# A change to a kernel

A Trainium2 kernel in raw Bass. Each change is traced through the code before it is run; then its result is given, and at the end why.

## The inputs

From the reference program:

~~~python
D_MODEL = 1024
BATCH = 1
SEQ = 1024
DEPTH = 1
N_MIXERS = 4
EPS = 1e-6
LN_EPS = 1e-5
CHUNK = 128
D_FF = 4 * D_MODEL
GM_WIDTH = 2 * D_MODEL
GM_GROUPS = 8
GM_GDIM = GM_WIDTH // GM_GROUPS
S5_WIDTH = D_MODEL
S5_GROUP = 16
S5_GROUPS = S5_WIDTH // S5_GROUP
S5_STATE = 64
S5_DT_MIN = 1e-3
S5_DT_MAX = 1e-1
RET_HEADS = max(4, D_MODEL // 256)
RET_DK = D_MODEL // RET_HEADS
RET_DV = 2 * RET_DK
RET_QD = RET_HEADS * RET_DK
RET_VD = RET_HEADS * RET_DV
ROPE_BASE = 10000.0
SC_WIDTH = D_MODEL
CONV_WIDTH = 3
kernel_name = "interleaved_hybrid_gmlp_s5_retnet_shortconv"
~~~

The reference program's inputs, by name, type and shape:

~~~text
x: float32 [1, 1024, 1024]
norm1_g: float32 [1, 1024]
norm2_g: float32 [1, 1024]
mlp_w1: float32 [1, 1024, 4096]
mlp_w2: float32 [1, 4096, 1024]
final_g: float32 [1024]
a_w_in: float32 [1, 1024, 4096]
a_ln_g: float32 [1, 2048]
a_ws: float32 [1, 8, 128, 128]
a_bs: float32 [1, 8, 128]
a_w_out: float32 [1, 2048, 1024]
b_w_in: float32 [0, 1024, 1024]
b_log_dt: float32 [0, 64]
b_a_re: float32 [0, 64, 64]
b_a_im: float32 [0, 64, 64]
b_b_re: float32 [0, 64, 64, 16]
b_b_im: float32 [0, 64, 64, 16]
b_c_re: float32 [0, 64, 16, 64]
b_c_im: float32 [0, 64, 16, 64]
b_d: float32 [0, 1024]
b_w_glu: float32 [0, 1024, 2048]
c_w_in: float32 [0, 1024, 6144]
c_gn_g: float32 [0, 2048]
c_w_out: float32 [0, 2048, 1024]
d_w_in: float32 [0, 1024, 3072]
d_conv_w: float32 [0, 3, 1, 1024]
d_w_out: float32 [0, 1024, 1024]
~~~

## The kernel

This version passes the check below. Lines that stand in the diff are not repeated here, as marked.

~~~python
from contextlib import ExitStack
import concourse.bass as bass
from concourse import mybir
F32 = mybir.dt.float32
F32R = mybir.dt.float32r
ALU = mybir.AluOpType
ACT = mybir.ActivationFunctionType
P = 128
T = 1024
D = 1024
W = 2 * D
F = 4 * D
GROUPS = 8
NB = 512
MT = T // P
KT = D // P
JT = W // P
HALF = T // NB
BANKS = 8
JB = NB // P
RING = 4
AHEAD = RING - 1
PAIRS = 4
SCRATCH = 4
EPS = 1e-6
LN_EPS = 1e-5
G_V, G_U, G_OUT, G_MLP = 0, W // NB, 2 * W // NB, 2 * W // NB + 2 * D // NB
MLP_BLOCKS = F // (8 * P)
N_GROUPS = G_MLP + 4 * MLP_BLOCKS
TILES = 8 * N_GROUPS
FILL_X = 1
FILL_V = FILL_X + 2 * KT
FILL_WS = FILL_V + 8 * 4
FILL_U = FILL_WS + 2
FILL_OUT = FILL_U + 16 * 4
FILL_MLP = FILL_OUT + 16 * 2
AR_V = 2 * KT
AR_U = AR_V + 8 * 4
AR_OUT = AR_U + 8 * 4
AR_MLP = AR_OUT + 8 * 2
DR_X = 1
DR_V = DR_X + 2 * KT
DR_U = DR_V + 2
DR_OUT = DR_U + 8 * 4
DR_MLP = DR_OUT + 16 * 2
GATE_CREDIT = 8
def phys(k):
    return (k + KT // 2) % KT
def begun(tile):
    return tile + 1
def ds(start, size):
    return bass.ds(start, size)
def trunk(nc, x, norm1_g, norm2_g, mlp_w1, mlp_w2, final_g, a_w_in, a_ln_g, a_ws, a_bs, a_w_out, out):
    x_v = x.rearrange("a (m p) d -> p (a m) d", p=P)
    out_v = out.rearrange("a (m p) d -> p (a m) d", p=P)
    w_in_v = a_w_in.rearrange("a (k p) c -> p (a k) c", p=P)
    w_out_v = a_w_out.rearrange("a (e p) c -> p (a e) c", p=P)
    w1_v = mlp_w1.rearrange("a (k p) c -> p (a k) c", p=P)
    w2_v = mlp_w2.rearrange("a (f p) c -> p (a f) c", p=P)
    ws_v = a_ws.rearrange("a g t s -> t (a g) s")
    with ExitStack() as ctx:
        def sb(name, shape, dt=F32):
            return ctx.enter_context(nc.sbuf_tensor(name, shape, dt))
        def sem(name):
            return ctx.enter_context(nc.semaphore(name))
        ps = ctx.enter_context(nc.psum_tensor("banks", [P, BANKS, NB], F32))
        raw = sb("raw_weights", [P, PAIRS, 2, NB])
        w_high = sb("w_high", [P, RING, NB], F32R)
        w_low = sb("w_low", [P, RING, NB], F32R)
        act_high = sb("act_high", [P, KT, T], F32R)
        act_low = sb("act_low", [P, KT, T], F32R)
        rows = sb("rows", [P, MT, D])
        vn = rows[:, 0:MT // 2, :].rearrange("p (a c) (b j e) -> p (a c b) j e", c=1, b=2, j=JB)
        u = rows[:, MT // 2:MT, :]
        scratch = sb("scratch", [P, SCRATCH, NB])
        ws_nat = scratch[:, 0:2, :].rearrange("p a (g s) -> p (a g) s", s=P)
        ws_t = sb("ws_t", [P, GROUPS, P])
        bias = sb("bias", [P, GROUPS, P])
        final_b = ws_t.ap().rearrange("p g s -> p (g s)")
        ident = sb("ident", [P, P])
        gain_rows = sb("gain_rows", [2 * KT + JT, P])
        gains = sb("gains", [P, 2 * KT + JT])
        g1, g2, ln_g = gains[:, 0:KT], gains[:, KT:2 * KT], gains[:, 2 * KT:]
        x_sq = sb("x_sq", [P, MT])
        x_ms = sb("x_ms", [P, MT])
        x_rms = sb("x_rms", [P, MT])
        x_rstd = sb("x_rstd", [P, MT])
        ln_stats = sb("ln_stats", [P, MT, W // NB, 6])
        ln_mv = sb("ln_mv", [P, MT, 2])
        ln_ve = sb("ln_ve", [P, MT])
        ln_std = sb("ln_std", [P, MT])
        ln_rstd = sb("ln_rstd", [P, MT])
# ... lines 93 to 99 stand in the diff
        with nc.sbuf_tensor("v_then_gated", [P, JT, MT, P], F32) as v:
            pass
# ... lines 102 to 107 stand in the diff
        ws_landed = sem("ws_landed")
        bias_landed = sem("bias_landed")
        x_again = sem("x_again")
        final_landed = sem("final_landed")
        out_stored = sem("out_stored")
        w_high_done = sem("w_high_done")
        w_low_done = sem("w_low_done")
        tile_begun = sem("tile_begun")
        bank_full = sem("bank_full")
        act_read = sem("act_read")
        dve_read = sem("dve_read")
        ident_zero = sem("ident_zero")
        ident_done = sem("ident_done")
        ws_masked = sem("ws_masked")
        x_squared = sem("x_squared")
        x_meaned = sem("x_meaned")
        x_rooted = sem("x_rooted")
        x_inverted = sem("x_inverted")
        x_scaled = sem("x_scaled")
        ln_counted = sem("ln_counted")
        ln_step = sem("ln_step")
        ln_rooted = sem("ln_rooted")
        vn_done = sem("vn_done")
        gate_done = sem("gate_done")
        g_high_done = sem("g_high_done")
        g_low_done = sem("g_low_done")
        y_squared = sem("y_squared")
        y_step = sem("y_step")
        squared_done = sem("squared_done")
        hid_high_done = sem("hid_high_done")
        hid_low_done = sem("hid_low_done")
        o_half = sem("o_half")
        o_squared = sem("o_squared")
        o_meaned = sem("o_meaned")
        o_rooted = sem("o_rooted")
        o_inverted = sem("o_inverted")
        o_done = sem("o_done")
# ... lines 145 to 168 stand in the diff
                        sp.dma_start(final_b, final_g.rearrange("(a d) -> a d", a=1).to_broadcast([P, D]))\
                          .then_inc(final_landed, 16)
# ... lines 171 to 180 stand in the diff
            sp.wait_ge(out_stored, 16 * MT)
        @block.gpsimd
        def _(pool):
            nc.gpsimd.memset(ident[:, :], 0.0).then_inc(ident_zero, 1)
            pool.wait_ge(ident_zero, 1)
            nc.gpsimd.affine_select(out=ident[:, :], in_=ident[:, :], compare_op=ALU.not_equal, fill=1.0,
                                    base=0, pattern=[[-1, P]], channel_multiplier=1).then_inc(ident_done, 1)
            pool.wait_ge(ws_landed, 16)
# ... lines 189 to 198 stand in the diff
                for k in range(AHEAD, AHEAD + 8):
                    split_low(g * 8 + k, k % 8)
            with pool.Fori(0, 4) as b:
                for k in range(AHEAD, AHEAD + 8):
                    split_low(b * 8 + (8 * G_U + k), k % 8)
                for i in range(BANKS):
                    pool.wait_ge(dve_read, b * 8 + (DR_U + i + 1))
                    nc.gpsimd.tensor_tensor(gated[:, ds(b * JB + i // 2, 1), NB * (i % 2):NB * (i % 2 + 1)],
# ... lines 207 to 217 stand in the diff
            act.dma_start(gain_rows[KT:2 * KT, :], norm2_g.rearrange("a (k p) -> (a k) p", p=P))\
               .then_inc(gains_landed, 16)
            act.dma_start(gain_rows[2 * KT:, :], a_ln_g.rearrange("a (k p) -> (a k) p", p=P)).then_inc(gains_landed, 16)
# ... lines 221 to 231 stand in the diff
                        between(k - AHEAD)
# ... lines 233 to 257 stand in the diff
                                     ACT.Gelu_apprx_tanh).then_inc(act_read, 1)
            act.wait_ge(x_squared, MT)
            split_high_group(0, range(AHEAD + 1, AHEAD + 8))
            for m in range(MT):
                gelu_v(0, m)
            with act.Fori(1, G_U) as n:
                split_high_group(n)
                for m in range(MT):
                    gelu_v(n, m)
            act.wait_ge(ln_step, MT + 1)
            nc.scalar.activation(ln_std[:, :], ln_ve[:, :], ACT.Sqrt).then_inc(ln_rooted, 1)
            with act.Fori(0, 4) as b:
                split_high_group(b + G_U)
                for i in range(BANKS):
                    act.wait_ge(bank_full, b * 16 + (FILL_U + i + 1))
                    act.wait_ge(gate_done, b * 8 + (i + 1))
                    nc.scalar.activation(u[:, i // 2, NB * (i % 2):NB * (i % 2 + 1)], ps[:, i, :],
                                         ACT.Gelu_apprx_tanh).then_inc(act_read, 1)
            def g_high(t):
                e = t % JT
                if t < JT:
                    act.wait_ge(gate_done, GATE_CREDIT + 2 * e + 2)
                if t >= RING:
                    act.wait_ge(tile_begun, begun(8 * G_OUT + t - RING + 1))
                nc.scalar.activation(act_high[:, t % RING, :], gated[:, e, :], ACT.Copy).then_inc(g_high_done, 1)
            def y_high(n, i):
                k = phys(n * JB + i % JB)
                act.wait_ge(bank_full, FILL_OUT + 16 * n + 8 + i + 1)
                nc.scalar.activation(act_high[:, k, NB * (i // JB):NB * (i // JB + 1)], ps[:, i, :], ACT.Copy,
                                     scale=g2[:, n * JB + i % JB:n * JB + i % JB + 1]).then_inc(act_read, 1)
            for t in range(AHEAD):
                g_high(t)
            for n in range(2):
                for eh in range(2):
                    def ahead(k):
                        t = JT * n + 8 * eh + k + AHEAD
                        if t < 2 * JT:
                            g_high(t)
                    split_high_group(G_OUT + 2 * n + eh, between=ahead)
                for i in range(BANKS):
                    y_high(n, i)
            for m in range(MT):
                nc.scalar.activation(gated[:, m, :], rows[:, m, :], ACT.Square,
                                     accum_out=y_sq[:, m:m + 1]).then_inc(y_squared, 1)
            def square(count, i):
                act.wait_ge(act_read, count + (AR_MLP + i + 1))
                nc.scalar.activation(scratch[:, i % SCRATCH], scratch[:, i % SCRATCH], ACT.Square)\
                  .then_inc(squared_done, 1)
            def mlp_block(b, last):
                with act.Fori(0, 2) as s:
                    split_high_group(b * 4 + s + G_MLP)
                    for i in range(BANKS):
                        act.wait_ge(bank_full, b * 32 + s * 8 + (FILL_MLP + i + 1))
                        act.wait_ge(hid_low_done, b * 16 + s * 8 + (i + 1))
                        nc.scalar.activation(scratch[:, i % SCRATCH], ps[:, i, :], ACT.Relu).then_inc(act_read, 1)
                        if i:
# ... lines 314 to 321 stand in the diff
            with act.Fori(0, MLP_BLOCKS - 1) as b:
# ... lines 323 to 331 stand in the diff
        def _(dve):
# ... lines 333 to 345 stand in the diff
                nc.vector.scalar_tensor_tensor(
# ... lines 347 to 361 stand in the diff
                    nc.vector.bn_stats(ln_stats[:, m, ds(n, 1), :], v[:, ds(n * JB, JB), m, :])\
                      .then_inc(ln_counted, 1)
            for i in range(2):
                dve.wait_ge(bank_full, FILL_WS + i + 1)
                nc.vector.tensor_copy(ws_t[:, 4 * i:4 * i + 4, :],
                                      ps[:, 6 + i, :].rearrange("p (g s) -> p g s", s=P)).then_inc(dve_read, 1)
            dve.wait_ge(ln_counted, MT * (W // NB))
            for m in range(MT):
                nc.vector.bn_aggr(ln_mv[:, m, :], ln_stats[:, m, :, :].rearrange("p a b -> p (a b)"))\
                  .then_inc(ln_step, 1)
            dve.wait_ge(ln_step, MT)
            nc.vector.tensor_scalar(ln_ve[:, :], ln_mv[:, :, 1], LN_EPS, None, ALU.add).then_inc(ln_step, 1)
            dve.wait_ge(ln_rooted, 1)
# ... lines 375 to 381 stand in the diff
                                            ln_rstd[:, m:m + 1], ALU.subtract, ALU.mult).then_inc(vn_done, 1)
                for i in range(BANKS):
                    dve.wait_ge(bank_full, b * 16 + (FILL_U + 8 + i + 1))
                    dve.wait_ge(gate_done, b * 8 + (GATE_CREDIT + i + 1 - SCRATCH))
                    nc.vector.scalar_tensor_tensor(
                        out=scratch[:, i % SCRATCH, :].rearrange("p (c t) -> p c t", t=P),
                        in0=ps[:, i, :].rearrange("p (c t) -> p c t", t=P),
# ... lines 389 to 400 stand in the diff
                    g_low(t)
                if n == 0:
                    dve.wait_ge(x_again, 16)
                for m in range(MT):
                    dve.wait_ge(bank_full, FILL_OUT + 16 * n + m + 1)
                    nc.vector.tensor_tensor(rows[:, m, n * NB:(n + 1) * NB], ps[:, m, :],
                                            rows[:, m, n * NB:(n + 1) * NB], ALU.add).then_inc(dve_read, 1)
                for i in range(BANKS):
                    kk = n * JB + i % JB
                    low_half(phys(kk), i // JB, i, g2[:, kk:kk + 1],
                             FILL_OUT + 16 * n + 8 + i + 1, AR_OUT + 8 * n + i + 1)
            dve.wait_ge(y_squared, MT)
            nc.vector.tensor_scalar(y_ms[:, :], y_sq[:, :], 1.0 / D, EPS, ALU.mult, ALU.add).then_inc(y_step, 1)
            dve.wait_ge(y_step, 1)
            nc.vector.reciprocal(y_r2[:, :], y_ms[:, :]).then_inc(y_step, 1)
            dve.wait_ge(y_step, 2)
            dve.sem_inc(hid_low_done, SCRATCH)
            def hidden(j, i):
                return hid_high[:, ds(j, 1), NB * (i % 2):NB * (i % 2 + 1)], \
                    hid_low[:, ds(j, 1), NB * (i % 2):NB * (i % 2 + 1)]
            def hidden_low(count, j, i):
                high, low = hidden(j, i)
# ... lines 423 to 429 stand in the diff
                        high, low = hidden(s * JB + i // 2, i)
                        nc.vector.tensor_copy(high, scratch[:, i % SCRATCH:i % SCRATCH + 1, :])\
                          .then_inc(hid_high_done, 1)
# ... lines 433 to 449 stand in the diff
            def products(bank, high, low, moving_high, moving_low, start, stop, first_of_tile):
                first = nc.tensor.matmul(ps[:, bank, :], high, moving_high, start=start, stop=False)
                if first_of_tile:
                    first.then_inc(tile_begun, 1)
                nc.tensor.matmul(ps[:, bank, :], high, moving_low, start=False, stop=False)
# ... lines 455 to 467 stand in the diff
                        free(i)
                    c = slice(i // 2 * P, (i // 2 + 1) * P)
                    h = slice(NB * (i % 2), NB * (i % 2 + 1))
                    products(i, w_high[:, k % RING, c], w_low[:, k % RING, c], mov_high[:, h], mov_low[:, h],
                             start, stop, i == 0)
            pe.wait_ge(ident_done, 1)
            pe.wait_ge(gains_landed, 48)
            n_gains = 2 * KT + JT
            nc.tensor.transpose(ps[:, 7, 0:n_gains], gain_rows[:, :], ident[0:n_gains, 0:n_gains])\
              .then_inc(bank_full, 1)
            for m in range(MT // 2):
                pe.wait_ge(x_scaled, m + 1)
                for k in range(KT):
                    if m == 0 and k == 7:
                        pe.wait_ge(dve_read, DR_X)
# ... lines 483 to 503 stand in the diff
                for c in range(4):
                    tr = nc.tensor.transpose(ps[:, 6 + i, c * P:(c + 1) * P], ws_nat[:, 4 * i + c, :], ident[:, :])
                tr.then_inc(bank_full, 1)
            with pe.Fori(0, W // NB) as b:
                for k in range(KT):
                    pe.wait_ge(w_low_done, b * 8 + (8 * G_U + k + 1))
                    def free(i):
                        pe.wait_ge(act_read, b * 8 + (AR_U - 7 + i))
                        pe.wait_ge(dve_read, b * 8 + (DR_U - 7 + i))
                    weights_stationary(k, act_high[:, k], act_low[:, k], k == 0, k == KT - 1, free if k == 0 else None)
                pe.wait_ge(vn_done, b * 8 + 8)
                for i in range(BANKS):
                    pe.wait_ge(act_read, b * 8 + (AR_U + i + 1))
                    for c in range(4):
                        mm = nc.tensor.matmul(ps[:, i, c * P:(c + 1) * P], vn[:, 4 * (i % 2) + c, i // 2, :],
                                              ws_t[:, ds(b * 2 + i // 4, 1), :], start=True, stop=True)
                    mm.then_inc(bank_full, 1)
            for n in range(2):
                for e in range(JT):
                    t = JT * n + e
                    pe.wait_ge(w_low_done, 8 * G_OUT + t + 1)
                    pe.wait_ge(g_low_done, t + 1)
                    def free(m):
                        pe.wait_ge(dve_read, DR_OUT + 16 * n - 7 + m)
                    tokens_stationary(e, act_high[:, t % RING], act_low[:, t % RING], e == 0, e == JT - 1,
                                      free if e == 0 else None)
                for i in range(BANKS):
                    pe.wait_ge(dve_read, DR_OUT + 16 * n + (4 if i < 4 else 8))
                    for c in range(4):
                        kk = JB * n + i % JB
# ... lines 534 to 558 stand in the diff
    import concourse.bacc as _bacc
    from concourse import mybir as _mybir
    from concourse.bass_utils import run_bass_kernel_spmd as _run
    nc = _bacc.Bacc("TRN2", target_bir_lowering=False, num_devices=1, dynamic_dma_scratch_size=4096)
    arrays, args = {}, []
    for name in _INS:
        a = _np.ascontiguousarray(inputs[name])
        arrays[f"in_{name}_dram"] = a
        args.append(nc.dram_tensor(f"in_{name}_dram", a.shape, _mybir.dt.from_np(a.dtype), kind="ExternalInput").ap())
    args.append(nc.dram_tensor("out_0_dram", (1, T, D), F32, kind="ExternalOutput").ap())
    trunk(nc, *args)
    r = _run(nc, [arrays], core_ids=[0])
    return r.results[0]["out_0_dram"]
~~~

## The check

Each version is built for the chip and then run in the instruction-level simulator with its race detector on. The run must end, and the outputs must be finite and agree with the reference within bounds. A version can fail by a data race, a semaphore race, a deadlock, NaN or inf, wrong values, a read of memory that it has not written, or a refusal by the build. The simulator fills memory that was never written with NaN and refuses most reads of bytes that still belong to an earlier tile.

## Change 1, to the kernel above

~~~diff
--- before.py
+++ after.py
@@ -93,7 +93,9 @@
         y_sq = sb("y_sq", [P, MT])
         y_ms = sb("y_ms", [P, MT])
         y_r2 = sb("y_r2", [P, MT])
-        o_sq = sb("o_sq", [P, MT])
+        o_sq_a = sb("o_sq_a", [P, MT])
+        o_sq_b = sb("o_sq_b", [P, MT])
+        o_ms_a = sb("o_ms_a", [P, MT])
         o_ms = sb("o_ms", [P, MT])
         o_rms = sb("o_rms", [P, MT])
         o_rstd = sb("o_rstd", [P, MT])
@@ -102,6 +104,8 @@
         hid_high = sb("hid_high", [P, KT, T], F32R)
         hid_low = sb("hid_low", [P, KT, T], F32R)
         gated = v.ap().rearrange("p j m e -> p j (m e)")
+        def last_w(k):
+            return act_high[:, k, 0:NB], act_low[:, k, 0:NB]
         raw_landed = [sem(f"raw_landed{q}") for q in range(PAIRS)]
         x_landed = [sem(f"x_landed{m}") for m in range(MT)]
         gains_landed = sem("gains_landed")
@@ -145,24 +149,23 @@
         block = ctx.enter_context(nc.Block())
         @block.sync
         def _(sp):
-            def load_group(g, source, first):
+            def load_group(g, source):
                 for q in range(PAIRS):
-                    if not first:
-                        sp.wait_ge(w_low_done, (g - 1) * 8 + (2 * q + 2))
+                    sp.wait_ge(w_low_done, g * 8 + (2 * q + 2 - 8))
                     sp.dma_start(raw[:, q], source(q)).then_inc(raw_landed[q], 16)
-            for m in range(MT // 2):
-                sp.dma_start(rows[:, m], x_v[:, m]).then_inc(x_landed[m], 16)
-            load_group(0, lambda q: w_in_v[:, 2 * q:2 * q + 2, W:W + NB], True)
-            for m in range(MT // 2, MT):
-                sp.dma_start(rows[:, m], x_v[:, m]).then_inc(x_landed[m], 16)
+            for half in range(2):
+                for m in range(MT // 2 * half, MT // 2 * (half + 1)):
+                    sp.dma_start(rows[:, m], x_v[:, m]).then_inc(x_landed[m], 16)
+                for q in range(PAIRS // 2 * half, PAIRS // 2 * (half + 1)):
+                    sp.dma_start(raw[:, q], w_in_v[:, 2 * q:2 * q + 2, W:W + NB]).then_inc(raw_landed[q], 16)
             with sp.Fori(1, 4) as n:
-                load_group(n, lambda q: w_in_v[:, 2 * q:2 * q + 2, ds(n * NB + W, NB)], False)
+                load_group(n, lambda q: w_in_v[:, 2 * q:2 * q + 2, ds(n * NB + W, NB)])
             with sp.Fori(0, 4) as b:
-                load_group(b + G_U, lambda q: w_in_v[:, 2 * q:2 * q + 2, ds(b * NB, NB)], False)
+                load_group(b + G_U, lambda q: w_in_v[:, 2 * q:2 * q + 2, ds(b * NB, NB)])
             for n in range(2):
                 for eh in range(2):
                     load_group(G_OUT + 2 * n + eh,
-                               lambda q: w_out_v[:, 8 * eh + 2 * q:8 * eh + 2 * q + 2, n * NB:(n + 1) * NB], False)
+                               lambda q: w_out_v[:, 8 * eh + 2 * q:8 * eh + 2 * q + 2, n * NB:(n + 1) * NB])
                     if n == 0 and eh == 1:
                         sp.wait_ge(gate_done, GATE_CREDIT + 2 * JT)
                         sp.dma_start(rows[:, :, :], x_v).then_inc(x_again, 16)
@@ -171,10 +174,10 @@
             with sp.Fori(0, MLP_BLOCKS) as b:
                 with sp.Fori(0, 2) as s:
                     load_group(b * 4 + s + G_MLP,
-                               lambda q: w1_v[:, 2 * q:2 * q + 2, ds(b * (8 * P) + s * NB, NB)], False)
+                               lambda q: w1_v[:, 2 * q:2 * q + 2, ds(b * (8 * P) + s * NB, NB)])
                 with sp.Fori(0, 2) as n:
                     load_group(b * 4 + n + (G_MLP + 2),
-                               lambda q: w2_v[:, ds(b * 8 + 2 * q, 2), ds(n * NB, NB)], False)
+                               lambda q: w2_v[:, ds(b * 8 + 2 * q, 2), ds(n * NB, NB)])
             for m in range(MT):
                 sp.wait_ge(o_done, m + 1)
                 sp.dma_start(out_v[:, m], rows[:, m]).then_inc(out_stored, 16)
@@ -189,10 +192,11 @@
             nc.gpsimd.affine_select(out=ws_nat, in_=ws_nat, compare_op=ALU.is_ge, fill=0.0, base=0,
                                     pattern=[[0, GROUPS], [-1, P]], channel_multiplier=1).then_inc(ws_masked, 1)
             pool.sem_inc(gate_done, GATE_CREDIT)
-            def split_low(tile, k):
+            def split_low(tile, k, last=False):
+                high, low = last_w(k) if last else (w_high[:, k % RING], w_low[:, k % RING])
                 pool.wait_ge(w_high_done, tile + 1)
-                nc.gpsimd.tensor_tensor(w_low[:, k % RING], raw[:, k // 2, k % 2],
-                                        w_high[:, k % RING].bitcast(F32), ALU.subtract).then_inc(w_low_done, 1)
+                nc.gpsimd.tensor_tensor(low, raw[:, k // 2, k % 2], high.bitcast(F32), ALU.subtract)\
+                  .then_inc(w_low_done, 1)
             for k in range(AHEAD):
                 split_low(k, k)
             with pool.Fori(0, G_U) as g:
@@ -207,11 +211,13 @@
                                             scratch[:, i % SCRATCH:i % SCRATCH + 1, :],
                                             u[:, i // 2:i // 2 + 1, NB * (i % 2):NB * (i % 2 + 1)],
                                             ALU.mult).then_inc(gate_done, 1)
-            with pool.Fori(G_OUT, N_GROUPS - 1) as g:
+            with pool.Fori(G_OUT, N_GROUPS - 2) as g:
                 for k in range(AHEAD, AHEAD + 8):
                     split_low(g * 8 + k, k % 8)
             for k in range(AHEAD, 8):
-                split_low(8 * (N_GROUPS - 1) + k, k)
+                split_low(8 * (N_GROUPS - 2) + k, k)
+            for k in range(8):
+                split_low(8 * (N_GROUPS - 1) + k, k, last=True)
         @block.scalar
         def _(act):
             act.dma_start(gain_rows[0:KT, :], norm1_g.rearrange("a (k p) -> (a k) p", p=P)).then_inc(gains_landed, 16)
@@ -221,11 +227,12 @@
             act.dma_start(ws_nat, ws_v).then_inc(ws_landed, 16)
             act.dma_start(bias.ap().rearrange("p g t -> p (g t)"),
                           a_bs.rearrange("a g t -> a (g t)").to_broadcast([P, GROUPS * P])).then_inc(bias_landed, 16)
-            def split_high(tile, landed, k, wait_slot=True):
+            def split_high(tile, landed, k, wait_slot=True, last=False):
+                high = last_w(k)[0] if last else w_high[:, k % RING]
                 act.wait_ge(raw_landed[k // 2], landed)
                 if wait_slot:
                     act.wait_ge(tile_begun, begun(tile - RING + 1))
-                nc.scalar.activation(w_high[:, k % RING], raw[:, k // 2, k % 2], ACT.Copy).then_inc(w_high_done, 1)
+                nc.scalar.activation(high, raw[:, k // 2, k % 2], ACT.Copy).then_inc(w_high_done, 1)
             def split_high_group(g, steps=range(AHEAD, AHEAD + 8), between=None):
                 for k in steps:
                     if between:
@@ -233,25 +240,26 @@
                     split_high(g * 8 + k, g * 16 + 16 * (1 + k // 8), k % 8)
             def x_high(hf, k):
                 act.wait_ge(bank_full, FILL_X + KT * hf + k + 1)
-                nc.scalar.activation(act_high[:, k, NB * hf:NB * (hf + 1)], ps[:, k, :], ACT.Copy,
+                nc.scalar.activation(act_high[:, k, NB * hf:NB * (hf + 1)], ps[:, k if hf == 0 else 4 + k % 4, :], ACT.Copy,
                                      scale=g1[:, k:k + 1]).then_inc(act_read, 1)
-            act.wait_ge(dve_read, 1)
-            for m in range(MT):
+            def square_x(m):
                 act.wait_ge(x_landed[m], 16)
                 nc.scalar.activation(gated[:, m, :], rows[:, m, :], ACT.Square,
                                      accum_out=x_sq[:, m:m + 1]).then_inc(x_squared, 1)
                 act.wait_ge(x_meaned, m + 1)
                 nc.scalar.activation(x_rms[:, m:m + 1], x_ms[:, m:m + 1], ACT.Sqrt).then_inc(x_rooted, 1)
-                if m >= MT // 2:
-                    for k in (2 * (m - MT // 2), 2 * (m - MT // 2) + 1):
-                        x_high(0, k)
-                if m == MT - 2:
-                    split_high(0, 16, 0, wait_slot=False)
-            for k in range(1, AHEAD):
-                split_high(k, 16, k, wait_slot=False)
+            act.wait_ge(dve_read, DR_X)
+            for m in range(MT // 2):
+                square_x(m)
+            split_high(0, 16, 0, wait_slot=False)
+            for k in range(KT):
+                x_high(0, k)
+                if k in (1, 3, 5):
+                    split_high(k // 2 + 1, 16, k // 2 + 1, wait_slot=False)
+            for m in range(MT // 2, MT):
+                square_x(m)
             for k in range(KT):
                 x_high(1, k)
-            split_high(AHEAD, 16, AHEAD, wait_slot=False)
             def gelu_v(n, m):
                 act.wait_ge(bank_full, n * 8 + (FILL_V + m + 1))
                 nc.scalar.activation(v[:, ds(n * JB, JB), m, :], ps[:, m, :].rearrange("p (j e) -> p j e", e=P),
@@ -314,8 +322,10 @@
                             square(b * 16 + s * 8, i - 1)
                     square(b * 16 + s * 8, BANKS - 1)
                 if last:
-                    split_high_group(b * 4 + (G_MLP + 2))
-                    split_high_group(b * 4 + (G_MLP + 3), range(AHEAD, 8))
+                    split_high_group(N_GROUPS - 2, range(AHEAD, 8))
+                    act.wait_ge(tile_begun, begun(8 * (N_GROUPS - 2)))
+                    for k in range(8):
+                        split_high(8 * (N_GROUPS - 1) + k, 16 * N_GROUPS, k, wait_slot=False, last=True)
                 else:
                     with act.Fori(0, 2) as n:
                         split_high_group(b * 4 + n + (G_MLP + 2))
@@ -323,9 +333,13 @@
                 mlp_block(b, False)
             mlp_block(MLP_BLOCKS - 1, True)
             for m in range(MT):
+                act.wait_ge(dve_read, DR_MLP + 16 * MLP_BLOCKS - 16 + m + 1)
+                nc.scalar.activation(act_low[:, m, NB:], rows[:, m, 0:NB], ACT.Square,
+                                     accum_out=o_sq_a[:, m:m + 1]).then_inc(o_half, 1)
+            for m in range(MT):
                 act.wait_ge(dve_read, DR_MLP + 16 * MLP_BLOCKS - 8 + m + 1)
-                nc.scalar.activation(act_high[:, m, :], rows[:, m, :], ACT.Square,
-                                     accum_out=o_sq[:, m:m + 1]).then_inc(o_squared, 1)
+                nc.scalar.activation(act_high[:, m, NB:], rows[:, m, NB:], ACT.Square,
+                                     accum_out=o_sq_b[:, m:m + 1]).then_inc(o_squared, 1)
                 act.wait_ge(o_meaned, m + 1)
                 nc.scalar.activation(o_rms[:, m:m + 1], o_ms[:, m:m + 1], ACT.Sqrt).then_inc(o_rooted, 1)
         @block.vector
@@ -333,13 +347,6 @@
             dve.wait_ge(bank_full, 1)
             nc.vector.tensor_copy(gains[:, :], ps[:, 7, 0:2 * KT + JT]).then_inc(dve_read, 1)
             dve.wait_ge(dve_read, 1)
-            def rstd_step(m, squares, squared, ms, meaned, rms, rooted, rstd, inverted):
-                c = slice(m, m + 1)
-                dve.wait_ge(squared, m + 1)
-                nc.vector.tensor_scalar(ms[:, c], squares[:, c], 1.0 / D, EPS, ALU.mult, ALU.add).then_inc(meaned, 1)
-                dve.wait_ge(rooted, m + 1)
-                nc.vector.reciprocal(rstd[:, c], rms[:, c]).then_inc(inverted, 1)
-                dve.wait_ge(inverted, m + 1)
             def low_half(k, hf, bank, gain, full, high):
                 dve.wait_ge(bank_full, full)
                 dve.wait_ge(act_read, high)
@@ -347,15 +354,20 @@
                     out=act_low[:, k, NB * hf:NB * (hf + 1)], in0=ps[:, bank, :], scalar=gain,
                     in1=act_high[:, k, NB * hf:NB * (hf + 1)].bitcast(F32),
                     op0=ALU.mult, op1=ALU.subtract).then_inc(dve_read, 1)
-            for m in range(MT):
-                rstd_step(m, x_sq, x_squared, x_ms, x_meaned, x_rms, x_rooted, x_rstd, x_inverted)
-                nc.vector.tensor_scalar(rows[:, m, :], rows[:, m, :], x_rstd[:, m:m + 1], None, ALU.mult)\
-                  .then_inc(x_scaled, 1)
-                if m >= MT // 2:
-                    for k in (2 * (m - MT // 2), 2 * (m - MT // 2) + 1):
-                        low_half(k, 0, k, g1[:, k:k + 1], FILL_X + k + 1, k + 1)
-            for k in range(KT):
-                low_half(k, 1, k, g1[:, k:k + 1], FILL_X + KT + k + 1, KT + k + 1)
+            for hf in range(2):
+                for m in range(4 * hf, 4 * hf + 4):
+                    c = slice(m, m + 1)
+                    dve.wait_ge(x_squared, m + 1)
+                    nc.vector.tensor_scalar(x_ms[:, c], x_sq[:, c], 1.0 / D, EPS, ALU.mult, ALU.add)\
+                      .then_inc(x_meaned, 1)
+                    dve.wait_ge(x_rooted, m + 1)
+                    nc.vector.reciprocal(x_rstd[:, c], x_rms[:, c]).then_inc(x_inverted, 1)
+                    dve.wait_ge(x_inverted, m + 1)
+                    nc.vector.tensor_scalar(rows[:, m, :], rows[:, m, :], x_rstd[:, c], None, ALU.mult)\
+                      .then_inc(x_scaled, 1)
+                for k in range(KT):
+                    low_half(k, hf, k if hf == 0 else 4 + k % 4, g1[:, k:k + 1],
+                             FILL_X + KT * hf + k + 1, KT * hf + k + 1)
             with dve.Fori(0, W // NB) as n:
                 for m in range(MT):
                     dve.wait_ge(act_read, n * 8 + (AR_V + m + 1))
@@ -375,7 +387,12 @@
             nc.vector.reciprocal(ln_rstd[:, :], ln_std[:, :]).then_inc(ln_step, 1)
             dve.wait_ge(ln_step, MT + 2)
             dve.wait_ge(bias_landed, 16)
-            with dve.Fori(0, 4) as b:
+            def g_low(t):
+                e = t % JT
+                dve.wait_ge(g_high_done, t + 1)
+                nc.vector.tensor_tensor(act_low[:, t % RING, :], gated[:, e, :],
+                                        act_high[:, t % RING, :].bitcast(F32), ALU.subtract).then_inc(g_low_done, 1)
+            def gating_block(b, last=False):
                 dve.wait_ge(bank_full, b * 16 + FILL_U)
                 for m in range(MT):
                     nc.vector.tensor_scalar(vn[:, m], v[:, ds(b * JB, JB), m, :], ln_mv[:, m, 0:1],
@@ -389,12 +406,12 @@
                         scalar=ln_g[:, ds(b * JB + i // 2, 1)],
                         in1=bias[:, ds(b * 2 + i // 4, 1), :].to_broadcast([P, JB, P]),
                         op0=ALU.mult, op1=ALU.add).then_inc(dve_read, 1)
-            def g_low(t):
-                e = t % JT
-                dve.wait_ge(g_high_done, t + 1)
-                nc.vector.tensor_tensor(act_low[:, t % RING, :], gated[:, e, :],
-                                        act_high[:, t % RING, :].bitcast(F32), ALU.subtract).then_inc(g_low_done, 1)
-            for t in range(AHEAD):
+                    if last and i == 5:
+                        g_low(0)
+            with dve.Fori(0, W // NB - 1) as b:
+                gating_block(b)
+            gating_block(W // NB - 1, last=True)
+            for t in range(1, AHEAD):
                 g_low(t)
             for n in range(2):
                 for t in range(JT * n + AHEAD, min(JT * (n + 1) + AHEAD, 2 * JT)):
@@ -423,7 +440,16 @@
                 dve.wait_ge(hid_high_done, count + (i + 1))
                 nc.vector.tensor_tensor(low, scratch[:, i % SCRATCH:i % SCRATCH + 1, :], high.bitcast(F32),
                                         ALU.subtract).then_inc(hid_low_done, 1)
-            with dve.Fori(0, MLP_BLOCKS) as b:
+            def add_tile(b, n, m):
+                dve.wait_ge(bank_full, b * 32 + n * 8 + (FILL_MLP + 16 + m + 1))
+                nc.vector.scalar_tensor_tensor(
+                    out=rows[:, m, ds(n * NB, NB)], in0=ps[:, m, :], scalar=y_r2[:, m:m + 1],
+                    in1=rows[:, m, ds(n * NB, NB)], op0=ALU.mult, op1=ALU.add).then_inc(dve_read, 1)
+            def add_output(b, n):
+                dve.wait_ge(dve_read, b * 16 + n * 8 + (DR_MLP - 8))
+                for m in range(MT):
+                    add_tile(b, n, m)
+            def mlp_block(b, last=False):
                 with dve.Fori(0, 2) as s:
                     for i in range(BANKS):
                         dve.wait_ge(squared_done, b * 16 + s * 8 + (i + 1))
@@ -433,17 +459,29 @@
                         if i:
                             hidden_low(b * 16 + s * 8, s * JB + (i - 1) // 2, i - 1)
                     hidden_low(b * 16 + s * 8, s * JB + JB - 1, BANKS - 1)
-                with dve.Fori(0, 2) as n:
-                    dve.wait_ge(dve_read, b * 16 + n * 8 + (DR_MLP - 8))
-                    for m in range(MT):
-                        dve.wait_ge(bank_full, b * 32 + n * 8 + (FILL_MLP + 16 + m + 1))
-                        nc.vector.scalar_tensor_tensor(
-                            out=rows[:, m, ds(n * NB, NB)], in0=ps[:, m, :], scalar=y_r2[:, m:m + 1],
-                            in1=rows[:, m, ds(n * NB, NB)], op0=ALU.mult, op1=ALU.add).then_inc(dve_read, 1)
+                if last:
+                    add_output(b, 0)
+                else:
+                    with dve.Fori(0, 2) as n:
+                        add_output(b, n)
+            with dve.Fori(0, MLP_BLOCKS - 1) as b:
+                mlp_block(b)
+            mlp_block(MLP_BLOCKS - 1, last=True)
+            dve.wait_ge(o_half, MT)
+            nc.vector.tensor_scalar(o_ms_a[:, :], o_sq_a[:, :], 1.0 / D, EPS, ALU.mult, ALU.add).then_inc(y_step, 1)
+            dve.wait_ge(y_step, 3)
             dve.wait_ge(final_landed, 16)
-            for m in range(MT):
-                rstd_step(m, o_sq, o_squared, o_ms, o_meaned, o_rms, o_rooted, o_rstd, o_inverted)
-                nc.vector.scalar_tensor_tensor(out=rows[:, m, :], in0=rows[:, m, :], scalar=o_rstd[:, m:m + 1],
+            dve.wait_ge(dve_read, DR_MLP + 16 * MLP_BLOCKS - 8)
+            for m in range(MT):
+                c = slice(m, m + 1)
+                add_tile(MLP_BLOCKS - 1, 1, m)
+                dve.wait_ge(o_squared, m + 1)
+                nc.vector.scalar_tensor_tensor(out=o_ms[:, c], in0=o_sq_b[:, c], scalar=1.0 / D, in1=o_ms_a[:, c],
+                                               op0=ALU.mult, op1=ALU.add).then_inc(o_meaned, 1)
+                dve.wait_ge(o_rooted, m + 1)
+                nc.vector.reciprocal(o_rstd[:, c], o_rms[:, c]).then_inc(o_inverted, 1)
+                dve.wait_ge(o_inverted, m + 1)
+                nc.vector.scalar_tensor_tensor(out=rows[:, m, :], in0=rows[:, m, :], scalar=o_rstd[:, c],
                                                in1=final_b, op0=ALU.mult, op1=ALU.mult).then_inc(o_done, 1)
         @block.tensor
         def _(pe):
@@ -455,13 +493,13 @@
                 last = nc.tensor.matmul(ps[:, bank, :], low, moving_high, start=False, stop=stop)
                 if stop:
                     last.then_inc(bank_full, 1)
-            def tokens_stationary(k, stat_high, stat_low, start, stop, free=None):
-                for m in range(MT):
+            def tokens_stationary(k, stat_high, stat_low, start, stop, free=None, tiles=range(MT), first=0):
+                for m in tiles:
                     if free:
                         free(m)
                     c = slice(m * P, (m + 1) * P)
                     products(m, stat_high[:, c], stat_low[:, c], w_high[:, k % RING], w_low[:, k % RING],
-                             start, stop, m == 0)
+                             start, stop, m == first)
             def weights_stationary(k, mov_high, mov_low, start, stop, free=None):
                 for i in range(BANKS):
                     if free:
@@ -483,21 +521,35 @@
                     tr = nc.tensor.transpose(ps[:, k, m * P:(m + 1) * P], rows[:, m, k * P:(k + 1) * P], ident[:, :])
                     if m == MT // 2 - 1:
                         tr.then_inc(bank_full, 1)
-            pe.wait_ge(x_scaled, MT)
-            for k in range(KT):
-                pe.wait_ge(dve_read, DR_X + k + 1)
-                for c in range(MT // 2):
-                    m = MT // 2 + c
-                    tr = nc.tensor.transpose(ps[:, k, c * P:(c + 1) * P], rows[:, m, k * P:(k + 1) * P], ident[:, :])
+            def x_second_half(k):
+                if k == 0:
+                    pe.wait_ge(x_scaled, MT)
+                pe.wait_ge(dve_read, DR_X + k + 4 + 1)
+                for c in range(4):
+                    tr = nc.tensor.transpose(ps[:, 4 + k % 4, c * P:(c + 1) * P],
+                                             rows[:, 4 + c, k * P:(k + 1) * P], ident[:, :])
                 tr.then_inc(bank_full, 1)
-            with pe.Fori(0, W // NB) as n:
+            def v_tile(n, k, free=None, tiles=range(MT), first=0):
+                pe.wait_ge(w_low_done, n * 8 + (k + 1))
+                tokens_stationary(k, act_high[:, k], act_low[:, k], k == 0, k == KT - 1, free, tiles, first)
+            for k in range(RING):
+                pe.wait_ge(dve_read, DR_X + (k + 1 if k else 4))
+                v_tile(0, k, None, range(4), first=4)
+                if k >= RING - 2:
+                    for kk in range(4 * (k - RING + 2), 4 * (k - RING + 3)):
+                        x_second_half(kk)
+            for k in range(RING):
+                pe.wait_ge(dve_read, DR_X + KT + k + 1)
+                def free_x(m):
+                    pe.wait_ge(dve_read, DR_X + KT + m + 1)
+                v_tile(0, k, free_x if k == 0 else None, range(4, MT), first=4)
+            for k in range(RING, KT):
+                v_tile(0, k)
+            with pe.Fori(1, W // NB) as n:
                 for k in range(KT):
-                    pe.wait_ge(w_low_done, n * 8 + (k + 1))
-                    def free(m):
-                        pe.wait_ge(dve_read, DR_X + KT + m + 1)
+                    def free_v(m):
                         pe.wait_ge(act_read, n * 8 + (AR_V - 7 + m))
-                    pe.wait_ge(dve_read, DR_X + KT + k + 1)
-                    tokens_stationary(k, act_high[:, k], act_low[:, k], k == 0, k == KT - 1, free if k == 0 else None)
+                    v_tile(n, k, free_v if k == 0 else None)
             pe.wait_ge(ws_masked, 1)
             for i in range(2):
                 pe.wait_ge(act_read, AR_U - 1 + i)
@@ -534,25 +586,40 @@
                         tr = nc.tensor.transpose(ps[:, i, c * P:(c + 1) * P],
                                                  rows[:, 4 * (i // JB) + c, kk * P:(kk + 1) * P], ident[:, :])
                     tr.then_inc(bank_full, 1)
-            with pe.Fori(0, MLP_BLOCKS) as b:
+            def hidden_products(b, s):
+                for k in range(KT):
+                    pe.wait_ge(w_low_done, b * 32 + s * 8 + (8 * G_MLP + k + 1))
+                    def free(i):
+                        pe.wait_ge(act_read, b * 16 + s * 8 + (AR_MLP - 7 + i))
+                        pe.wait_ge(dve_read, b * 16 + (DR_MLP - 7 + i))
+                    pe.wait_ge(dve_read, DR_OUT + 16 * (k // JB) + 8 + JB + k % JB + 1)
+                    weights_stationary(k, act_high[:, phys(k)], act_low[:, phys(k)], k == 0, k == KT - 1,
+                                       free if k == 0 else None)
+            def output_free(b, n, m):
+                pe.wait_ge(act_read, b * 16 + (AR_MLP + 8 + m + 1))
+                pe.wait_ge(dve_read, b * 16 + n * 8 + (DR_MLP - 7 + m))
+            def output_products(b, n):
+                for f in range(KT):
+                    pe.wait_ge(w_low_done, b * 32 + n * 8 + (8 * G_MLP + 16 + f + 1))
+                    pe.wait_ge(hid_low_done, b * 16 + (SCRATCH + 2 * f + 2))
+                    tokens_stationary(f, hid_high[:, f], hid_low[:, f], f == 0, f == KT - 1,
+                                      (lambda m: output_free(b, n, m)) if f == 0 else None)
+            with pe.Fori(0, MLP_BLOCKS - 1) as b:
                 with pe.Fori(0, 2) as s:
-                    for k in range(KT):
-                        pe.wait_ge(w_low_done, b * 32 + s * 8 + (8 * G_MLP + k + 1))
-                        def free(i):
-                            pe.wait_ge(act_read, b * 16 + s * 8 + (AR_MLP - 7 + i))
-                            pe.wait_ge(dve_read, b * 16 + (DR_MLP - 7 + i))
-                        pe.wait_ge(dve_read, DR_OUT + 16 * (k // JB) + 8 + JB + k % JB + 1)
-                        weights_stationary(k, act_high[:, phys(k)], act_low[:, phys(k)], k == 0, k == KT - 1,
-                                           free if k == 0 else None)
+                    hidden_products(b, s)
                 with pe.Fori(0, 2) as n:
-                    for f in range(KT):
-                        pe.wait_ge(w_low_done, b * 32 + n * 8 + (8 * G_MLP + 16 + f + 1))
-                        pe.wait_ge(hid_low_done, b * 16 + (SCRATCH + 2 * f + 2))
-                        def free(m):
-                            pe.wait_ge(act_read, b * 16 + (AR_MLP + 8 + m + 1))
-                            pe.wait_ge(dve_read, b * 16 + n * 8 + (DR_MLP - 7 + m))
-                        tokens_stationary(f, hid_high[:, f], hid_low[:, f], f == 0, f == KT - 1,
-                                          free if f == 0 else None)
+                    output_products(b, n)
+            with pe.Fori(0, 2) as s:
+                hidden_products(MLP_BLOCKS - 1, s)
+            output_products(MLP_BLOCKS - 1, 0)
+            pe.wait_ge(w_low_done, TILES)
+            for m in range(MT):
+                output_free(MLP_BLOCKS - 1, 1, m)
+                c = slice(m * P, (m + 1) * P)
+                for f in range(KT):
+                    high, low = last_w(f)
+                    products(m, hid_high[:, f, c], hid_low[:, f, c], high, low, f == 0, f == KT - 1,
+                             m == 0 and f == 0)
 _INS = ["x", "norm1_g", "norm2_g", "mlp_w1", "mlp_w2", "final_g", "a_w_in", "a_ln_g", "a_ws", "a_bs", "a_w_out"]
 def kernel(**inputs):
     import numpy as _np
~~~

### Trace

1. Hunks in order.
 - `o_sq` becomes `o_sq_a`, `o_sq_b` and `o_ms_a`.
 - `last_w(k)` names columns 0:512 of `act_high` and `act_low`.
 - SP interleaves the x and raw loads; `first` is dropped.
 - Pool sends tiles 216..223 to `last_w`.
 - ACT reorders squares, `x_high` and splits, puts the last group in `last_w`, and halves the final squares.
 - DVE unrolls `rstd_step`, peels the last gating block with an early `g_low(0)`, and peels the last MLP block.
 - PE splits v tiles 0..3 into two token halves, moves second-half x transposes to banks 4..7, and peels MLP block 3.

2. Constants: FILL_X=1, FILL_V=17, FILL_U=51, FILL_OUT=115, FILL_MLP=147. AR_V=16, AR_U=48, AR_MLP=96. DR_X=1, DR_U=19, DR_OUT=51, DR_MLP=83. G_U=4, G_OUT=8, G_MLP=12, N_GROUPS=28, TILES=224.

3. SP. The wait `g * 8 + (2 * q + 2 - 8)` equals the old `(g - 1) * 8 + (2 * q + 2)`. Group 0 has no wait in either form. Each `raw_landed[q]` ends at 28*16=448.

4. Start-up on ACT and DVE. `square_x(0..3)` pairs with DVE hf=0, m=0..3: `x_meaned`, `x_rooted` and `x_inverted` count 1..4. PE transposes rows 0..3 into banks 0..7 and raises bank_full to 2..9. `x_high(0,k)` waits `FILL_X + k + 1` = 2+k, and `low_half` waits act_read k+1, so dve_read becomes 2..9. Splits for k=1,3,5 give tiles 1,2,3, with tile 0 before them; raw pairs 0 and 1 are in SP's first half. The four tiles fill empty slots 0..3, so `wait_slot=False` costs nothing.

5. Are banks 0..3 free when the first v products land? PE waits `DR_X + (k + 1 if k else 4)`: k=0 needs 5, meaning `low_half(0,3)` is done, and each `low_half` waited for ACT's read. The k=1,2,3 waits of 3,4,5 are then met. Operands for m=0..3 are columns 0:512 of `act_high[:, k]`, the half just written.

6. Second-half transposes. `x_second_half(0)` waits x_scaled 8, then dve_read `DR_X + k + 4 + 1`: k=0 needs 6, where `low_half(0,4)` released bank 4. k=3 needs 9, bank 7. k=4 needs 10, `low_half(1,0)`, which read bank 4. k=7 needs 13, `low_half(1,3)`, bank 7. ACT and DVE both use `4 + k % 4` for hf=1. bank_full counts 10..17, and partial v products add none because `stop` is false for k<7. Transposes touch banks 4..7 while open groups sit in 0..3, so no `first_mm` clears another group's bits (the Trainium skill's PSUM page limits the clear to one bank).

7. Could this cycle? x_scaled 8 needs ACT squares 4..7, which follow `x_high(0,7)` and the split of tile 3. None of those wait on v products. v tile 3 needs w_low_done 4, which needs that same split. PE then waits for `x_high(1,*)` and `low_half(1,*)`, whose inputs are transposes already issued. No cycle.

8. Second pass: k=0 waits dve_read 10 for its operand, and `free_x(m)` for m=4..7 waits 14..17. The last reader of bank m is `low_half(1,m)`, at 1+8+m+1; m=4 gives 14, an exact match. After m=7 everything is at 17, so tiles 4..7 need no further operand wait. Bank 4..7 groups start with k=0 `start=True`; banks 0..3 continue with k=4.

9. Does `tile_begun` still free ring slots properly? The first pass uses `first=4` over range(4), so it never increments. The second increments at m=4. Tile 4 waits `begun(1)`=2, which comes from the second pass of tile 1, after both passes of tile 0; matmuls complete in order. Later tiles use first=0. Counts stay one per tile.

10. v for n=1..3: `free_v` waits act_read n*8+9+m; n=1,m=0 gives 17, `gelu_v(0,0)`. n=3,m=7 gives 40, `gelu_v(2,7)`. The x-phase dve_read wait that was removed is covered by step 8.

11. Gating. Three Fori trips plus b=3 reproduce counts. `g_low(0)` after i=5 waits g_high_done 1. ACT reaches `g_high(0)` after the U gelus of block 3, whose largest gate_done wait is 32, satisfied by the credit plus blocks 0..2. `g_high(0)` itself needs 10. So ACT does not depend on DVE's i=6,7. It writes `act_high[:,0]` after the U products ended, since ACT waited all eight fills. DVE writes `act_low[:,0]` after fill FILL_U+48+8+6, also later than those products. The remaining `g_low(1)`, `g_low(2)` keep the order.

12. Pool tail: Fori(8,26) covers tiles 67..210, then 211..215, then 216..223. ACT covers 203..210 in group 25's trip, 211..215, then the last eight. Counts agree, w_low_done ends at 224.

13. Is `last_w` free? Its last readers are the hidden products, tiles up to 207. ACT waits tile_begun `begun(208)`=209, the first output matmul, which is issued and completed after those. Pool writes the low part only after w_high_done 217+k, inheriting this order. `raw_landed` 448 requires SP's group 27, which waits w_low_done 210..216, all attainable from tiles 208..215. Output n=0 on PE does not need group 27. Operands are F32R like the ring, SBUF on Pool, and `bitcast(F32)` matches the existing use.

14. PE final part: `output_free(3,1,m)` waits act_read 153+m (last 160, all relus) and dve_read 132+m, which is the block 3, n=0 add of bank m. Each bank runs f=0..7, start at f=0 and stop at f=7. bank_full becomes 147+96+16+8+m+1=268+m, and `add_tile(3,1,m)` waits 268+m. Hidden data was fully waited during n=0 (68). One `tile_begun` fewer per tile matters to nobody: no later wait exists.

15. Final norm. ACT first loop waits 132+m, reads `rows` 0:512 and writes `act_low` 512:1024, disjoint from `last_w`. DVE may meanwhile write rows 512:1024 only. `o_half` 8 then y_step 3: earlier y_step increments number two. `dve_read` 139 covers all prior adds, including block 2's n=1 writes read by `add_tile`.

16. Second loop waits 140+m, which is the add of tile m, 83+56+m+1. o_squared then orders both the add and ACT's reads before DVE's last write of `rows[:, m]`. `o_ms` = sqb/D + (sqa/D + EPS), the right mean. `scalar=1.0 / D` is an immediate, and both tensors are SBUF at the same start partition. ACT's Sqrt waits o_meaned, reciprocal waits o_rooted, the scaling waits o_inverted. `o_half` was already declared, and no printed line of the old code increments it.

17. Deadlock at the end? DVE waits o_half before n=1 adds; ACT's halves need only n=0 adds; PE's last banks need only n=0 adds. Closed. SBUF grows by 64 bytes per partition. The aliasing of `hid_*` with `v` moves together. The diff leaves the wait ahead of the `final_b` load alone.

18. Nothing found fails. The riskiest access is the last weight group written over `act_high`/`act_low` columns 0:512, closed by `act.wait_ge(tile_begun, begun(8 * (N_GROUPS - 2)))`; next is the reuse of banks 4..7, closed by `free_x`. The forecast is a pass.

Verdict before the run: it passes the check (chance of passing: 91 in 100).

### Result

The version passed the check.

## Why change 1 passed

A near version failed with a data race:

~~~text
RaceCondition: Single-core race (core 0)
READ(w_high) without proper synchronization with prior op WRITE(w_high) which is Activation instruction #42, but this READ is only synchronized with Activation instructions through #38.
Prior Instruction I-653 : ACT Activation wait:S[tile_begun]>=2 out=[dt.float32r@w_high_set:[[2048, 128], [1, 512]]] in=[dt.float32@raw_weights_set+2048:[[4096, 128], [1, 512]], 0, 1, 0] func=ActivationFunctionType.Copy  update:S[w_high_done]++1
[cut]
~~~

From that version to this one:

~~~diff
--- before.py
+++ after.py
@@ -494,5 +494,5 @@
                 if stop:
                     last.then_inc(bank_full, 1)
-            def tokens_stationary(k, stat_high, stat_low, start, stop, free=None, tiles=range(MT)):
+            def tokens_stationary(k, stat_high, stat_low, start, stop, free=None, tiles=range(MT), first=0):
                 for m in tiles:
                     if free:
@@ -500,5 +500,5 @@
                     c = slice(m * P, (m + 1) * P)
                     products(m, stat_high[:, c], stat_low[:, c], w_high[:, k % RING], w_low[:, k % RING],
-                             start, stop, m == 0)
+                             start, stop, m == first)
             def weights_stationary(k, mov_high, mov_low, start, stop, free=None):
                 for i in range(BANKS):
@@ -530,10 +530,10 @@
                                              rows[:, 4 + c, k * P:(k + 1) * P], ident[:, :])
                 tr.then_inc(bank_full, 1)
-            def v_tile(n, k, free=None, tiles=range(MT)):
+            def v_tile(n, k, free=None, tiles=range(MT), first=0):
                 pe.wait_ge(w_low_done, n * 8 + (k + 1))
-                tokens_stationary(k, act_high[:, k], act_low[:, k], k == 0, k == KT - 1, free, tiles)
+                tokens_stationary(k, act_high[:, k], act_low[:, k], k == 0, k == KT - 1, free, tiles, first)
             for k in range(RING):
                 pe.wait_ge(dve_read, DR_X + (k + 1 if k else 4))
-                v_tile(0, k, None, range(4))
+                v_tile(0, k, None, range(4), first=4)
                 if k >= RING - 2:
                     for kk in range(4 * (k - RING + 2), 4 * (k - RING + 3)):
@@ -543,5 +543,5 @@
                 def free_x(m):
                     pe.wait_ge(dve_read, DR_X + KT + m + 1)
-                v_tile(0, k, free_x if k == 0 else None, range(4, MT))
+                v_tile(0, k, free_x if k == 0 else None, range(4, MT), first=4)
             for k in range(RING, KT):
                 v_tile(0, k)
~~~

The fragile place is v group 0, whose tiles 0..3 are now read in two passes, for the 128-token blocks m=0..3 and then m=4..7. ACT refills ring slot 0 with tile 4 once `tile_begun` reaches `begun(1)` = 2. That count proves tile 0 is finished only if no tile counts before its second pass.

In the near version `products(..., m == 0)` counted in the first pass over `range(4)`. The first matmul of tile 1's first pass brought the count to 2 while tile 0's second pass was still to come. The message fits. The write waits `S[tile_begun]>=2`, goes to `w_high` offset 0 (slot 0), and reads `raw_weights` at +2048, which is pair 2, tile 4. The unsynchronised READ is likely the second-pass matmul of tile 0, whose `w_low_done` wait covers only the earlier write; the message does not name it.

Here `first=4` with `m == first` never matches in `range(4)` and matches once in `range(4, MT)`. Count 2 then follows every read of tile 0, because matmuls complete in program order (the Trainium skill's TensorE page). `for k in range(RING, KT)` keeps `first=0`, so each tile still counts once. The deciding rule, that a slot's release must follow its last read, comes from the code and the message.

On a chip. No chip run of this version is shown, and a pass in the simulator leaves that open.

The trace in hindsight. The forecast was right. Step 9 decided it: it placed the `tile_begun` increment in the second pass and tied tile 4's wait of 2 to tile 1, exactly the near version's fault.

Step 14 is false in "One `tile_begun` fewer per tile": the last eight tiles give one increment in all, seven fewer, and no later wait needs them. Step 15 is false in "DVE may meanwhile write rows 512:1024 only": DVE may still be adding columns 0:512 of later row tiles, and its n=1 adds wait for `o_half` 8; ACT waits 132+m per tile, so nothing collides.

The pass settles for the simulator the doubts about banks 4..7 and `last_w`. Step 17 left the `final_b` wait untraced.

To carry over. When a loop that reads a ring slot is split into two passes, check that the increment releasing the slot is raised once per tile and only in the pass holding the last reads, then follow the writer's wait value to that pass.
